# A change to a kernel

A Trainium2 kernel in raw Bass. Each change is traced through the code before it is run; then its result is given, and at the end why.

## The inputs

From the reference program:

~~~python
D_MODEL = 1024
BATCH = 1
SEQ = 256
DEPTH = 2
HEAD_DIM = 64
GDN_HEADS = 6
RET_HEADS = 4
MLSTM_HEADS = 6
GDN_WIDTH = GDN_HEADS * HEAD_DIM
RET_WIDTH = RET_HEADS * HEAD_DIM
MLSTM_WIDTH = MLSTM_HEADS * HEAD_DIM
D_MIX = GDN_WIDTH + RET_WIDTH + MLSTM_WIDTH
CONV_WIDTH = 4
CHUNK = 64
ROPE_BASE = 10000.0
N_GROUPS = 4
EXPERTS_PER_GROUP = 8
N_EXPERTS = N_GROUPS * EXPERTS_PER_GROUP
TOP_K = 2
D_EXPERT = D_MODEL // 4
EPS = 1e-6
IN_SPLITS = (3 * GDN_WIDTH, GDN_WIDTH, GDN_HEADS, GDN_HEADS,
             RET_WIDTH, RET_WIDTH, RET_WIDTH, RET_WIDTH,
             2 * MLSTM_WIDTH, MLSTM_WIDTH, MLSTM_WIDTH, MLSTM_HEADS, MLSTM_HEADS)
D_IN_PROJ = sum(IN_SPLITS)
kernel_name = 'hymba_style_gdn_retention_mlstm_hmoe'
_drawn_inputs = setup_inputs
def setup_inputs(seed: int = 0) -> dict:
    key = jax.random.key(seed)
    ks = jax.random.split(key, 24)
    f32 = jnp.float32
    L = DEPTH
    def normal(k, shape, scale):
        return scale * jax.random.normal(k, shape, f32)
    def gain(k, shape):
        return 1.0 + 0.02 * jax.random.normal(k, shape, f32)
    a_init = jax.random.uniform(ks[4], (L, GDN_HEADS), f32, 1.0, 16.0)
    dt = jnp.exp(jax.random.uniform(ks[5], (L, GDN_HEADS), f32, math.log(1e-3), math.log(1e-1)))
    dt_bias = dt + jnp.log(-jnp.expm1(-dt))
    f_bias = jnp.linspace(3.0, 6.0, MLSTM_HEADS, dtype=f32)[None, :] + normal(ks[10], (L, MLSTM_HEADS), 0.1)
    return {
        'x': normal(ks[0], (BATCH, SEQ, D_MODEL), 1.0),
        'norm_mix': gain(ks[1], (L, D_MODEL)),
        'w_in': normal(ks[2], (L, D_MODEL, D_IN_PROJ), D_MODEL ** -0.5),
        'gdn_conv': normal(ks[3], (L, CONV_WIDTH, 3 * GDN_WIDTH), CONV_WIDTH ** -0.5),
        'gdn_a_log': jnp.log(a_init),
        'gdn_dt_bias': dt_bias,
        'gdn_norm': gain(ks[6], (L, GDN_WIDTH)),
        'ret_norm': gain(ks[7], (L, RET_WIDTH)),
        'mlstm_conv': normal(ks[8], (L, CONV_WIDTH, 2 * MLSTM_WIDTH), CONV_WIDTH ** -0.5),
        'mlstm_i_bias': normal(ks[9], (L, MLSTM_HEADS), 0.1),
        'mlstm_f_bias': f_bias,
        'mlstm_norm': gain(ks[11], (L, MLSTM_WIDTH)),
        'w_out': normal(ks[12], (L, D_MIX, D_MODEL), D_MIX ** -0.5),
        'norm_ffn': gain(ks[13], (L, D_MODEL)),
        'router_group': normal(ks[14], (L, D_MODEL, N_GROUPS), D_MODEL ** -0.5),
        'router_expert': normal(ks[15], (L, D_MODEL, N_EXPERTS), D_MODEL ** -0.5),
        'router_bias': normal(ks[16], (L, N_EXPERTS), 0.01),
        'expert_gate': normal(ks[17], (L, N_EXPERTS, D_MODEL, D_EXPERT), D_MODEL ** -0.5),
        'expert_up': normal(ks[18], (L, N_EXPERTS, D_MODEL, D_EXPERT), D_MODEL ** -0.5),
        'expert_down': normal(ks[19], (L, N_EXPERTS, D_EXPERT, D_MODEL), D_EXPERT ** -0.5),
        'norm_final': gain(ks[20], (D_MODEL,)),
    }
def setup_inputs(seed=0):
    import zlib
    import numpy as np
    out = dict(_drawn_inputs(seed))
    spreads = {}
    factors = {'ret_norm': 4.353,
     'mlstm_i_bias': 64.0,
     'norm_final': 25.769,
     'gdn_norm': 8.326,
     'mlstm_norm': 3.984,
     'router_bias': 3.616,
     'norm_ffn': 2.793}
    for name, (base, spread) in spreads.items():
        noise = np.random.default_rng([zlib.crc32(name.encode()), seed]).standard_normal(out[name].shape)
        drawn = base * np.exp(spread * noise) if base else spread * noise
        out[name] = __import__('jax').numpy.asarray(drawn.astype(out[name].dtype))
    for name, factor in factors.items():
        out[name] = (out[name] * factor).astype(out[name].dtype)
    return out
~~~

## The kernel

This version passes the check below. Parts that the changes do not touch are left out, as marked.

~~~python
from contextlib import ExitStack
import math
import concourse.bass as bass
from concourse import mybir
F32 = mybir.dt.float32
BF16 = mybir.dt.bfloat16
U32 = mybir.dt.uint32
I32 = mybir.dt.int32
ALU = mybir.AluOpType
ACT = mybir.ActivationFunctionType
AX_X = mybir.AxisListType.X
P = 128
LAYERS = 2
D = 1024
T = 256
TT = T // P
KD = D // P
HD = 64
GH, RH, MH = 6, 4, 6
GP, RP, MP = GH // 2, RH // 2, MH // 2
MIX = GP + RP + MP
# ... lines 22 to 31 left out
CAP = P // 4
# ... lines 33 to 36 left out
QK_SCALE = HD ** -0.5
GW, RW, MW = GH * HD, RH * HD, MH * HD
# ... lines 39 to 49 left out
PROJ = [(("gdn", s), [(COLS * s, min(COLS, 3 * GW - COLS * s))]) for s in range(5)]
PROJ.insert(1, ("gatesT", [(C_B, 2 * GH), (C_I, 2 * MH)]))
PROJ += [(("gate", 0), [(C_Z, COLS)]), (("gate", 1), [(C_Z + COLS, P)]), (("gate", 2), [(C_RG, RW)]),
         (("gate", 3), [(C_MO, COLS)]), (("gate", 4), [(C_MO + COLS, P)])]
PROJ += [(("rqk", 0), [(C_RQ, COLS)]), (("rqk", 1), [(C_RQ + RW, COLS)])]
PROJ += [(("mv", s), [(C_MV + P * s, P)]) for s in range(2)]
PROJ += [(("mqk", s), [(C_MQ + COLS * s, COLS)]) for s in range(3)]
PROJ += [(("rv", 0), [(C_RV, RW)]), (("mv", 2), [(C_MV + 2 * P, P)])]
# ... lines 58 to 66 left out
LATE = ["before", "headsum"]
CONST = ["cum", "nsuffix"]
LEVELS = [2 ** i for i in range(1, 6)]
HALF = GH * TT * HD
NLVL = P + len(LEVELS) * HD
TRIO = GH // 2
# ... lines 73 to 81 left out
NLATE = len(LATE) * P + 32
NRW = KD * NLOG
# ... lines 84 to 94 left out
def load_plan():
# ... lines 96 to 100 left out
    for _ in range(LAYERS):
        wide = expert_slots(ring)
        turns = {b: [last.get(b)] for b in ring + wide[0:2]}
# ... lines 104 to 109 left out
            gone(wide[m % len(wide)], "moe", turns)
        loads = []
        for b in [ring[i % RING] for i in range(NMIX)] + [wide[m % len(wide)] for m in range(NMOE)]:
            landed[b] = landed.get(b, 0) + 16
            loads.append((b, turns[b].pop(0), landed[b]))
        plan.append((loads, wide[NMOE % len(wide)], last["D"][1], last["Y"][1], mixed))
        ring = sorted(ring, key=lambda b: last[b][1])
    return [p[0] for p in plan], plan[-1][1], last, [p[2] for p in plan], [p[3] for p in plan], [p[4] for p in plan]
def psum_plan():
    front = [(("gdn", 0), 4), ("ssq", 5), (("gdn", 1), 7), ("gatesT", 6), ("gates", 0), (("gdn", 2), 1), ("rows", 2), ("cols", 3)]
    front += [(("gdn", 3), 4), (("gdn", 4), 5), (("gate", 0), 6)] + [(("nrm", s), (7, 0, 1)[s]) for s in range(3)]
    front += [(("gate", 1), 1)] + [(("vt", p), (6, 2, 3)[p]) for p in range(GP)] + [(("gate", 2), 4)]
    for p, b in enumerate(((6, 2, 3, 1), (5, 6, 3, 0), (2, 4, 5, 6))):
        front += [(("kq0", 2 * p), b[0]), (("kq0", 2 * p + 1), b[1]), (("kq1", 2 * p), b[2]), (("kq1", 2 * p + 1), b[3])]
    front += [(("gate", 3), 7), (("A", 0), 1), (("A", 1), 0), (("A", 2), 3), (("gate", 4), 6)]
    inv = []
    for lev in range(1, 7):
        inv += [("W", lev, g) for g in range(2)] + [("X", lev, g) for g in range(2)]
        inv += [("Z", lev, g, j) for g in range(2) for j in range(TT)]
# ... lines 129 to 136 stand in the diff
    return front + inv + late
def trunk(nc, x_in, consts, level_masks, params, w_mix, router_w, e_gate, e_up, e_down, gain_final, row_store, out):
    loads, gain_slot, last_use, scratch_free, y_free, last_mix = load_plan()
    bank_of, uses, per_layer = {}, [0] * 8, {}
    for name, b in psum_plan():
        bank_of[name] = (b, uses[b])
        uses[b] += 1
    with ExitStack() as ctx:
        def sb(name, shape, dt=F32):
            return ctx.enter_context(nc.sbuf_tensor(name, shape, dt))
        def sem(name, each_layer=0):
            made = ctx.enter_context(nc.semaphore(name))
            per_layer[made.num] = each_layer
            return made
# ... lines 151 to 161 left out
        kqp = shared[:, o:o + 6 * T].rearrange("p (c a t) -> p c a t", c=GP, a=2)
        o += 6 * T
        kf = shared[:, o:o + 3 * T].rearrange("p (c t) -> p c t", c=GP)
# ... lines 165 to 194 left out
        late = space[:, NRW:NRW + NLATE]
        pars = space[:, NRW + NLATE:NRW + NLATE + LAYERS * NPAR].rearrange("p (l n) -> p l n", l=LAYERS)
        gffn = sb("gffn", [P, LAYERS, KD])
        ones = sb("ones", [P, P])
        epsc = sb("epsc", [P, 1])
# ... lines 200 to 219 left out
        fold = late[:, len(LATE) * P:NLATE]
# ... lines 221 to 226 left out
        def c(name):
            if name in LATE:
                return late[:, LATE.index(name) * P:(LATE.index(name) + 1) * P]
            return kept[:, KEPT.index(name), :] if name in KEPT else cst[:, CONST.index(name), :]
# ... lines 231 to 237 left out
        AE = [shared[:, HALF * i:HALF * (i + 1)] for i in range(3)] + [raw[:, HALF * i:HALF * (i + 1)] for i in range(3)]
        AE = [a.rearrange("p (m t) -> p m t", m=12) for a in AE]
# ... lines 240 to 243 left out
        sqn = xxt[:, 0:6 * T].rearrange("p (c t) -> p c t", c=6)
        rn = xxt[:, 6 * T:12 * T].rearrange("p (c t) -> p c t", c=6)
# ... lines 246 to 254 left out
        rkf = work[:, NKQ:NKQ + 512].rearrange("p (c t) -> p c t", c=RP)
# ... lines 256 to 259 left out
        gsq = late_buf[:, 1280:2048].rearrange("p (c t) -> p c t", c=GP)
        rtmp = kqp[:, 0:RP, 1, :]
        rsq = kq[:, 4096:4608].rearrange("p (c t) -> p c t", c=2)
        rrr = kq[:, 2560:3072].rearrange("p (c t) -> p c t", c=2)
# ... lines 264 to 283 left out
        ps = ctx.enter_context(nc.psum_tensor("ps", [P, 8, 512], F32))
        full = [sem(f"bank_full{b}", uses[b]) for b in range(8)]
        free = [sem(f"bank_free{b}", uses[b]) for b in range(8)]
# ... lines 287 to 299 left out
        gdn_decays_in = [sem(f"gdn_decays_in{p}", 16) for p in range(GP)]
# ... lines 301 to 306 left out
        sq_ready = sem("sq_ready", 3)
# ... lines 308 to 312 left out
        kq_ready = sem("kq_ready", GH)
        vb_ready = sem("vb_ready", 3)
        a_ready = sem("a_ready", 3)
        xt0_ready = sem("xt0_ready", 3)
        xt_ready = sem("xt_ready", 12)
        xe_ready = sem("xe_ready", 12)
        x_ready = sem("x_ready", 12)
        w_ready = sem("w_ready", 12)
# ... lines 321 to 326 stand in the diff
        partner_in = [sem(f"partner_in{a}", 64) for a in range(2)]
        rows_stored = sem("rows_stored", 32)
        decays_in = sem("decays_in", 16 * MH)
        floors_in = sem("floors_in", 16 * MH)
        rq_ready = sem("rq_ready", 2)
        val_ready = sem("val_ready", 3)
        mq_ready = sem("mq_ready", 6)
        gate_ready = sem("gate_ready", 7)
        rdec_ready = sem("rdec_ready", RH)
        p_ready = sem("p_ready", RH + MH)
# ... lines 337 to 350 left out
        sums = sem("sums")
# ... lines 352 to 397 left out
        def upto(l, s, n):
            return l * per_layer[s.num] + n
# ... lines 400 to 405 left out
        def _(sync):
            first = loads[0][0][0]
            for j in range(4):
                sync.dma_start(xT[:, 2 * j:2 * j + 2, :], x_in[:, 2 * j:2 * j + 2, :]).then_inc(x_loaded[j], 16)
                part = slice(j * SLOT // 4, (j + 1) * SLOT // 4)
# ... lines 411 to 418 left out
            for l in range(LAYERS):
# ... lines 420 to 422 left out
                for i in range(1 - l, NMIX):
# ... lines 424 to 436 left out
                    if i == 16:
                        by_pair_row = row_store[l, 2].rearrange("(p r) t -> p r t", r=32)
                        sync.wait_ge(gdn_rows_stored, upto(l, gdn_rows_stored, 16))
                        for p in range(GP):
                            sync.dma_start(KQ[:, 2 * p:2 * p + 2, 1, 0:T],
                                           row_store[l, 2, 32 * p:32 * p + 2, :].unsqueeze(0).to_broadcast([P, 2, T])).then_inc(gdn_decays_in[p], 16)
                        for a in range(2):
                            sync.dma_start(betab[64 * a:64 * a + 64, :, :],
                                           by_pair_row[:, 2 + a, :].unsqueeze(0).to_broadcast([64, GP, T])).then_inc(betas_in, 16)
                    if l == 0 and i == 2:
                        sync.dma_start(late, consts[:, NCONST:NCONST + NLATE]).then_inc(late_in, 16)
                        sync.dma_start(shapes[:, 0:NCONST], consts[:, 0:NCONST]).then_inc(const_in, 16)
                    if l and i == 5:
                        sync.wait_ge(moe_freed, scratch_free[l - 1])
                        sync.dma_start(late, consts[:, NCONST:NCONST + NLATE]).then_inc(late_in, 16)
# ... lines 452 to 454 left out
                for m in range(NMOE):
# ... lines 456 to 463 left out
                    if m == 7:
                        sync.wait_ge(mix_ready, upto(l, mix_ready, GP))
# ... lines 466 to 472 left out
                    src = (e_gate, e_up, e_down)[m % 12 // 4]
                    sync.dma_start(slot[b], src[l, 4 * (m // 12) + m % 4]).then_inc(arrived[b], 16)
# ... lines 475 to 481 left out
        def _(pool):
            pool.memset(ones[:, :], 1.0).then_inc(init_done, 1)
            pool.memset(epsc[:, :], EPS).then_inc(init_done, 1)
# ... lines 485 to 506 left out
        def _(pe):
# ... lines 508 to 511 left out
            def begin(name):
                b, n = bank_of[name]
                if n or l:
                    pe.wait_ge(free[b], upto(l, free[b], n))
                return ps[:, b, :]
            def done(ins, name):
                ins.then_inc(full[bank_of[name][0]], 1)
# ... lines 519 to 525 left out
            def release():
                if held:
                    name = held.pop()
                    b, n = bank_of[name]
                    pe.wait_ge(full[b], upto(l, full[b], n + 1))
                    pe.sem_inc(mix_freed, 2 if name == ("mv", 0) else 1)
            def tile_cm(name, ct, ks=range(KD), ready=None):
                i = SLOT_OF[name]
                if ct == 0 and ks[0] == 0:
                    begin(name)
                    have_slot(i)
                bank = ps[:, bank_of[name][0], ct * T:(ct + 1) * T]
                for k in ks:
                    if ready:
                        ready(k)
                    mm = pe.matmul(bank, slot_w(i)[:, k, ct * P:(ct + 1) * P], hT3[:, k, :], start=(k == 0), stop=(k == KD - 1))
                if ct == WIDTH[name] // P - 1 and ks[-1] == KD - 1:
                    done(mm, name)
                    release()
                    held.append(name)
            def project_cm(name):
                for ct in range(WIDTH[name] // P):
                    tile_cm(name, ct)
            for l in range(LAYERS):
# ... lines 550 to 553 left out
                bank = begin(("gdn", 0))
                if l == 0:
                    for _ in range(WARM):
                        pe.matmul(ps[:, 3, 0:P], ones[:, :], ones[:, :], start=True, stop=True)
                else:
                    have_slot(0)
                def first_tile(ct, ks):
                    for k in ks:
                        if ct == 0 and k % 2 == 0:
                            pe.wait_ge(hU_ready, upto(l, hU_ready, k // 2 + 1))
                        mm = pe.matmul(bank[:, ct * T:(ct + 1) * T], slot_w(0)[:, k, ct * P:(ct + 1) * P], hU[:, k, :],
                                       start=(k == 0 and ct == 0), stop=(k == KD - 1 and ct == 1), skip_group_check=True)
# ... lines 566 to 577 left out
                sq_bank = begin("ssq")
                pe.wait_ge(sq_summed, upto(l, sq_summed, 1))
                done(pe.matmul(sq_bank[:, 0:T], ones[:, :], sq_in[:, 0, :], start=True, stop=True), "ssq")
                done(first_tile(1, range(4 if l else 6, KD)), ("gdn", 0))
                held.append(("gdn", 0))
                tile_cm(("gdn", 1), 0, ready=lambda k: pe.wait_ge(hT_ready, upto(l, hT_ready, k + 1)))
                gbank = begin("gatesT")
                have_slot(1)
                for k in range(KD):
                    part = slice(32 * (k % 4), 32 * (k % 4) + 32)
                    mm = pe.matmul(gbank[part, 0:T], slot_w(1)[:, k, 0:32], hT3[:, k, :], start=(k < 4), stop=(k >= 4),
                                   skip_group_check=True)
                done(mm, "gatesT")
                release()
                held.append("gatesT")
                tile_cm(("gdn", 1), 1)
                gbank = begin("gates")
# ... lines 595 to 600 left out
                done(mm, "gates")
                project_cm(("gdn", 2))
# ... lines 603 to 605 left out
                bank = begin("rows")
                for j in range(TT):
                    o_ = bank[0:96, j * P:(j + 1) * P]
                    pe.matmul(o_, selin[:, 0, j, :], c("cum"), start=True, stop=(j == 0))
                    if j:
                        pe.matmul(o_, selin[:, 2, 0, :], ones[:, :], start=False, stop=True)
                for j in range(TT):
                    mm = pe.matmul(bank[0:96, T + j * P:T + (j + 1) * P], selin[:, 1, j, :], c("ident"), start=True, stop=True)
                done(mm, "rows")
                bank = begin("cols")
                pe.matmul(bank[:, 0:24], c("cum"), dpos[:, :, :].rearrange("p j c -> p (j c)"), start=True, stop=False,
                          skip_group_check=True)
                pe.matmul(bank[:, 18:24], ones[:, :], dpos[:, 0, GH:GH + MH], start=False, stop=True, skip_group_check=True)
                mm = pe.matmul(bank[:, 24:24 + GH], c("nsuffix"), dpos[:, 0, 0:GH], start=True, stop=True)
                done(mm, "cols")
# ... lines 621 to 633 stand in the diff
                    bank = begin(("vt", p))
                    for j in range(TT):
                        mm = pe.transpose(bank[:, j * P:(j + 1) * P], raw3[:, 6 + p, j * P:(j + 1) * P], c("ident"))
                    done(mm, ("vt", p))
                def scores(p):
                    pe.wait_ge(kq_in_ready, upto(l, kq_in_ready, p + 1))
                    for a in range(2):
                        bank = begin(("kq0", 2 * p + a))
                        done(pe.matmul(bank[:, :], kf[half(a), p, 0:P], kqp[half(a), p, :, :], start=True, stop=True),
                             ("kq0", 2 * p + a))
                    for a in range(2):
                        bank = begin(("kq1", 2 * p + a))
                        done(pe.matmul(bank[:, 0:T], kf[half(a), p, P:T], kqp[half(a), p, :, P:T], start=True, stop=True),
                             ("kq1", 2 * p + a))
                def turn_scores(g):
                    bank = begin(("A", g))
# ... lines 650 to 653 left out
                    done(mm, ("A", g))
                tile_cm(("gate", 2), 0)
                scores(0)
                tile_cm(("gate", 2), 1)
                scores(1)
                tile_cm(("gate", 3), 0)
                scores(2)
                turn_scores(0)
                tile_cm(("gate", 3), 1)
                turn_scores(1)
                turn_scores(2)
                project_cm(("gate", 4))
                def beside(name, parts):
                    i = SLOT_OF[name]
                    n = WIDTH[name]
                    bank = ps[:, bank_of[name][0], :]
                    if parts[0] == 0:
                        begin(name)
# ... lines 672 to 678 left out
                    if parts[-1] == 7:
                        done(mm, name)
                        release()
                        held.append(name)
                def transpose_even(lev, g):
                    bank = begin(("X", lev, g))
# ... lines 685 to 687 left out
                    done(mm, ("X", lev, g))
                def filler(lev, behind):
                    if lev < 5:
                        tile_cm(("rqk", lev // 3), (lev - 1) % 2, range(4 * behind, 4 * behind + 4))
                    else:
                        j = lev - 5
                        bank = begin(("mv", 0)) if j == 0 and behind == 0 else ps[:, bank_of[("mv", 0)][0], :]
                        i = SLOT_OF[("mv", behind)]
# ... lines 696 to 700 left out
                        if behind:
                            release()
                            if j:
                                done(mm, ("mv", 0))
                                held.append(("mv", 0))
                for lev in range(1, 7):
                    for g in range(2):
                        bank = begin(("W", lev, g))
# ... lines 709 to 713 left out
                        for i, h in enumerate(range(TRIO * g, TRIO * g + TRIO)):
                            for j in range(TT):
                                mm = pe.matmul(bank[half(j), i * HD:(i + 1) * HD], AE[lev - 1][:, 2 * h + j, :],
                                               columns(XT[:, 2 * h + j, :], lev, 1), start=True, stop=True)
                        done(mm, ("W", lev, g))
# ... lines 719 to 721 left out
                    rows_ = HD if lev == 6 else P
                    for g in range(2):
                        z = [begin(("Z", lev, g, j)) for j in range(TT)]
                        pe.wait_ge(w_ready, upto(l, w_ready, 2 * (lev - 1) + g + 1))
                        pe.wait_ge(x_ready, upto(l, x_ready, 2 * (lev - 1) + g + 1))
                        for i, h in enumerate(range(TRIO * g, TRIO * g + TRIO)):
                            for j in range(TT):
                                mm = pe.matmul(z[j][0:rows_, i * HD:(i + 1) * HD], XC[half(j), h, 0:rows_], WC[half(j), h, :],
                                               start=True, stop=True)
                                if i == TRIO - 1:
                                    done(mm, ("Z", lev, g, j))
                    filler(lev, 1)
                tile_cm(("mqk", 0), 0)
                bank = begin("u1")
                pe.wait_ge(xt_ready, upto(l, xt_ready, 12))
                pe.wait_ge(vb_ready, upto(l, vb_ready, 3))
                for h in range(GH):
                    mm = pe.matmul(bank[:, h * HD:(h + 1) * HD], XT[:, 2 * h, :], vb[:, 0, h * HD:(h + 1) * HD],
                                   start=True, stop=True)
                done(mm, "u1")
                tile_cm(("mqk", 0), 1)
                bank = begin("t1")
                pe.wait_ge(u_ready, upto(l, u_ready, 1))
                for h in range(GH):
                    mm = pe.matmul(bank[:, h * HD:(h + 1) * HD], KQ[:, h, 0, P:2 * P], vb[:, 0, h * HD:(h + 1) * HD],
                                   start=True, stop=True)
                done(mm, "t1")
                tile_cm(("mqk", 1), 0)
                bank = begin("u2")
                pe.wait_ge(t1_ready, upto(l, t1_ready, 1))
                for h in range(GH):
                    mm = pe.matmul(bank[:, h * HD:(h + 1) * HD], XT[:, 2 * h + 1, :], vb[:, 1, h * HD:(h + 1) * HD],
                                   start=True, stop=True)
                done(mm, "u2")
                def pair_out(bank, c0, value, weights):
                    for a in range(2):
                        pe.matmul(bank[half(a), c0:c0 + T], value(a, 0), weights[a][:, 0:T], start=True, stop=False)
                    for a in range(2):
                        mm = pe.matmul(bank[half(a), c0 + P:c0 + T], value(a, 1), weights[a][:, T:384], start=False, stop=True)
                    return mm
                def head(of, p):
                    return lambda a, j: of[:, j, (2 * p + a) * HD:(2 * p + a + 1) * HD]
                def head_norm(cidx, src):
# ... lines 765 to 770 stand in the diff
                    pe.matmul(bank[:, 0:T], rkf[r_, h // 2, 0:P], kqp[r_, h // 2, 0, :], start=True, stop=True)
                    done(pe.matmul(bank[:, T:384], rkf[r_, h // 2, P:T], kqp[r_, h // 2, 0, P:T], start=True, stop=True), ("rs", h))
                def m_scores(p):
                    for a in range(2):
                        bank = begin(("ms", 2 * p + a))
                        pe.matmul(bank[:, 0:T], kf[half(a), p, 0:P], kqp[half(a), p, 1, :], start=True, stop=True)
                        done(pe.matmul(bank[:, T:384], kf[half(a), p, P:T], kqp[half(a), p, 1, P:T], start=True, stop=True),
                             ("ms", 2 * p + a))
                def m_out(p):
                    bank = begin(("o", 5 + p))
                    pe.wait_ge(p_ready, upto(l, p_ready, RH + 2 * p + 2))
                    pair_out(bank, 0, head(vm, p), [mprob[:, 2 * p, :], mprob[:, 2 * p + 1, :]])
                    done(pair_out(bank, T, lambda a, j: ones[:, 0:64],
                                  [mprob[:, 2 * p, :], mprob[:, 2 * p + 1, :]]), ("o", 5 + p))
                tile_cm(("mqk", 1), 1)
                pe.wait_ge(u_ready, upto(l, u_ready, 2))
                for p in range(GP):
                    bank = begin(("o", p))
                    done(pair_out(bank, 0, head(vb, p), [KQ[:, 2 * p, 1, :], KQ[:, 2 * p + 1, 1, :]]), ("o", p))
                pe.wait_ge(rq_ready, upto(l, rq_ready, 2))
# ... lines 791 to 798 stand in the diff
                pe.wait_ge(val_ready, upto(l, val_ready, 2))
                for p in range(RP):
                    bank = begin(("o", 3 + p))
                    pe.wait_ge(p_ready, upto(l, p_ready, 2 * p + 2))
                    done(pair_out(bank, 0, head(vr, p), rprob[2 * p:2 * p + 2]), ("o", 3 + p))
                pe.wait_ge(mq_ready, upto(l, mq_ready, 4))
                m_scores(0)
                release()
# ... lines 807 to 814 stand in the diff
                def project_out(n, ks):
                    b = bank_of[("wo", n)][0]
                    for k in ks:
                        have_slot(NPROJ + k // 2)
                        w = slot[loads[l][NPROJ + k // 2][0]][:, k % 2 * D + n * COLS:k % 2 * D + (n + 1) * COLS]
                        for i in range(2):
                            mm = pe.matmul(ps[:, b, i * T:(i + 1) * T], w[:, i * P:(i + 1) * P], mixT[:, k, :],
                                           start=(k == 0 and i == 0), stop=(k == KD - 1 and i == 1), skip_group_check=True)
# ... lines 823 to 825 left out
                def weights_read(turn, n):
                    pe.wait_ge(wo_read, upto(l, wo_read, turn))
                    pe.sem_inc(mix_freed, n)
                def buffers_read(name, n):
                    b, u = bank_of[name]
                    pe.wait_ge(full[b], upto(l, full[b], u + 1))
                    pe.sem_inc(mix_freed, n)
                def begin_out(n):
                    begin(("wo", n))
                    return project_out(n, range(GP))
                pe.wait_ge(mix_ready, upto(l, mix_ready, GP))
                begin_out(2)
                buffers_read(("ms", 5), 3)
# ... lines 839 to 844 left out
                head_norm(5, msq[:, 0, :])
                begin_out(1).then_inc(wo_read, 1)
                pe.wait_ge(mix_ready, upto(l, mix_ready, GP + RP))
                buffers_read(("o", 7), 3)
                head_norm(6, msq[:, 1, :])
# ... lines 850 to 853 left out
                head_norm(7, msq[:, 2, :])
# ... lines 855 to 862 left out
                def logits(n):
                    b = bank_of["logits"][0]
                    pe.wait_ge(x_mixed, upto(l, x_mixed, n + 1))
                    for k in (2 * n, 2 * n + 1):
                        for j in range(TT):
                            mm = pe.matmul(ps[:, b, j * T:j * T + COPIES * NLOG], xT[:, k, j * P:(j + 1) * P],
                                           rws[:, k:k + 1, :].to_broadcast([P, COPIES, NLOG]),
                                           start=(k == 0 and j == 0), stop=(k == KD - 1 and j == TT - 1), skip_group_check=True)
                    return mm
                for n in range(D // COLS):
                    done(project_out(n, [6, 7]), ("wo", n))
                    if n == 0:
                        weights_read(3, 1)
                    if n == 2:
                        begin("logits")
# ... lines 878 to 882 left out
                done(logits(3), "logits")
                bank = begin("nsum")
                pe.wait_ge(x_summed, upto(l, x_summed, 1))
                for j in range(TT):
                    mm = pe.matmul(bank[:, j * P:(j + 1) * P], hT3[:, 0, j * P:(j + 1) * P], ones[:, :], start=True, stop=True)
                done(mm, "nsum")
                for j in range(TT):
                    for half_ in range(2):
                        bank = begin(("xt", 2 * j + half_))
                        for kk in range(4):
                            mm = pe.matmul(bank[:, kk * P:(kk + 1) * P], xT[:, half_ * 4 + kk, j * P:(j + 1) * P], c("ident"),
                                           start=(kk == 0), stop=(kk == 3), skip_group_check=True)
                        done(mm, ("xt", 2 * j + half_))
                bank = begin("rank")
                pe.wait_ge(mask_ready, upto(l, mask_ready, 1))
                pe.matmul(bank[:, 0:64], c("before"), pick[:, 0, :, :], start=True, stop=False, skip_group_check=True)
                pe.matmul(bank[:, 32:96], ones[:, :], pick[:, 0, 0:1, :].to_broadcast([P, 2, EXPERTS]), start=False, stop=False,
                          skip_group_check=True)
                mm = pe.matmul(bank[:, 64:96], ones[:, :], pick[:, 0, 1, :], start=False, stop=True, skip_group_check=True)
                done(mm, "rank")
                b, u = bank_of["rank"]
                pe.wait_ge(full[b], upto(l, full[b], u + 1))
                pe.sem_inc(mix_freed, 1)
                for b in (4, 6, 7):
                    pe.wait_ge(free[b], upto(l, free[b], uses[b]))
# ... lines 908 to 919 left out
                b = bank_of["rank"][0]
                pe.wait_ge(free[b], upto(l, free[b], uses[b]))
                pe.wait_ge(routed, upto(l, routed, 1))
                for q in range(QUADS):
# ... lines 924 to 929 left out
                    with pe.Fori(0, nv) as r:
                        n = rounds_done(pe, rounds)
                        for m in range(2):
                            for i in range(4):
# ... lines 934 to 936 left out
                                for k in (2 * i, 2 * i + 1):
                                    for e in range(4):
                                        c0 = (k % 2 * 4 + e) * DE
                                        mm = pe.matmul(ps[32 * e:32 * e + 32, 5 + m, 0:DE], hq[:, k, 32 * e:32 * e + 32],
                                                       w[:, c0:c0 + DE], start=(k == 0), stop=(k == KD - 1), skip_group_check=True)
# ... lines 942 to 954 left out
                        def down(h, f):
                            w = slot_of(8 + 2 * h + f)
                            for e in range(4):
                                mm = pe.matmul(ps[32 * e:32 * e + 32, 5 + h, :], hmT[:, f, 32 * e:32 * e + 32],
                                               w[:, e * 512:(e + 1) * 512], start=(f == 0), stop=(f == 1), skip_group_check=True)
                            mm.then_inc(slot_done, 1)
                        def scatter(h, part):
                            if l + 1 < LAYERS:
                                for k in (4 * h + 2 * part, 4 * h + 2 * part + 1):
                                    mm = pe.matmul(ps[:, k // 2, k % 2 * T:(k % 2 + 1) * T], ysb[:, h, k % 4 * P:(k % 4 + 1) * P],
                                                   PwT[:, 0:T], start=False, stop=False, skip_group_check=True)
                            else:
                                j = 1 - part
                                mm = pe.matmul(ps[:, 2 * j + h, :], PwT[:, j * P:(j + 1) * P], ysb[:, h, :],
                                               start=False, stop=False, skip_group_check=True)
# ... lines 970 to 982 left out
        def _(act):
# ... lines 984 to 987 left out
            def link(ins):
                chain[0] += 1
                ins.then_inc(act_chain, 1)
                act.wait_ge(act_chain, chain[0])
            def get(name):
                b, n = bank_of[name]
                act.wait_ge(full[b], upto(l, full[b], n + 1))
                return ps[:, b, :]
            def conv_in(name, tiles, cin, i0):
                bank = get(name)
                for n_, _ in enumerate(tiles):
# ... lines 999 to 1001 left out
                    ins = act.activation(cin[:, i % 3, 3:3 + T], bank[:, n_ * T:(n_ + 1) * T], ACT.Copy)
                    link(ins)
                    act.sem_inc(cin_ready, 1)
                act.sem_inc(free[bank_of[name][0]], 1)
            def gates(s):
                bank = get(("gate", s))
# ... lines 1008 to 1011 left out
                act.sem_inc(free[bank_of[("gate", s)][0]], 1)
# ... lines 1013 to 1015 left out
            for l in range(LAYERS):
# ... lines 1017 to 1028 left out
                bank = get("ssq")
                link(act.activation(rstd_row[:, :], bank[:, 0:T], ACT.Ln, scale=1.0 / D, bias=epsc[:, :]))
                act.sem_inc(free[bank_of["ssq"][0]], 1)
                act.activation(rstd_row[:, :], rstd_row[:, :], ACT.Exp, scale=-0.5).then_inc(rstd_ready, 1)
                act.wait_ge(par_in, 16 * (l + 1))
                act.activation(ea[:, :], pv(l, "a_log", 0, GH), ACT.Exp).then_inc(gates_e, 1)
                act.wait_ge(gates_z, upto(l, gates_z, 1))
                link(act.activation(sp[:, 2, :, :], sp[:, 1, :, :], ACT.Exp, scale=-1.0))
                act.activation(sp[:, 3, :, :], sp[:, 2, :, :], ACT.Ln, bias=1.0).then_inc(gates_e, 1)
                act.wait_ge(gates_col, upto(l, gates_col, 1))
                act.activation(beta[:, :, :], sp[:, 0, :, 0:GH], ACT.Exp).then_inc(gates_e, 1)
# ... lines 1040 to 1042 left out
                conv_in(("gdn", 1), (2, 3), cin_g, 2)
                for t in (0, 1):
                    convolved(t)
                conv_in(("gdn", 2), (4, 5), cin_g, 4)
                for t in (2, 3, 4, 5):
                    convolved(t)
                act.wait_ge(raw_ready, upto(l, raw_ready, 6))
                for s in range(3):
                    act.activation(sqn[:, 2 * s:2 * s + 2, :], raw3[:, 2 * s:2 * s + 2, :], ACT.Square).then_inc(sq_ready, 1)
                conv_in(("gdn", 3), (6, 7), cin_g, 6)
                conv_in(("gdn", 4), (8,), cin_g, 8)
                for t in (6, 7, 8):
                    convolved(t)
                if l == 0:
                    act.wait_ge(const_in, 16)
# ... lines 1058 to 1065 stand in the diff
                act.wait_ge(betas_in, upto(l, betas_in, 32))
                for p in range(GP):
                    act.activation(betab[:, p, :], betab[:, p, :], ACT.Exp).then_inc(beta_ready, 1)
                gates(1)
                for h in range(GH):
                    act.wait_ge(earg_ready, upto(l, earg_ready, h + 1))
                    act.activation(KQ[:, h, 1, :], KQ[:, h, 1, :], ACT.Exp).then_inc(e_ready, 1)
                gates(2)
                get(("kq1", GH - 1))
                for g in range(3):
                    bank = get(("A", g))
                    own = bank.rearrange("p (m t) -> p m t", m=4)
                    for lev in range(1, 7):
                        ins = act.activation(AE[lev - 1][:, 4 * g:4 * g + 4, :].rearrange("p m t -> p (m t)"), columns(own, lev, 0), ACT.Copy)
                    link(ins)
                    act.sem_inc(a_ready, 1)
                    act.sem_inc(free[bank_of[("A", g)][0]], 1)
                gates(3)
                def rotary_in(a):
                    bank = get(("rqk", a))
                    link(act.activation(rraw[a], bank.rearrange("p (c t) -> p c t", c=2), ACT.Copy))
                    act.sem_inc(rraw_ready, 1)
                    act.sem_inc(free[bank_of[("rqk", a)][0]], 1)
                def values(name, dst):
                    bank = get(name)
                    n = T if name == ("mv", 0) else WIDTH[name]
                    link(act.activation(dst, bank[:, 0:TT * n].rearrange("p (j c) -> p j c", j=TT), ACT.Copy))
                    act.sem_inc(val_ready, 1)
                    act.sem_inc(free[bank_of[name][0]], 1)
                for lev in range(1, 7):
# ... lines 1096 to 1102 left out
                    for g in range(2):
                        bank = get(("X", lev, g))
                        link(act.activation(XC[:, TRIO * g:TRIO * g + TRIO, :], bank[:, 0:TRIO * P], ACT.Copy))
                        act.sem_inc(x_ready, 1)
                        act.sem_inc(free[bank_of[("X", lev, g)][0]], 1)
                    if lev == 1:
                        gates(4)
                        act.activation(mixT[:, 5:8, :], mixT[:, 5:8, :], ACT.Tanh, scale=0.5).then_inc(gate_ready, 1)
# ... lines 1111 to 1116 left out
                    if lev == 6:
                        values(("mv", 0), vm[:, :, 0:2 * P])
                def mlstm_in(s):
                    conv_in(("mqk", s), (0, 1), cin_m, 9 + 2 * s)
                def solved(i, name):
                    bank = get(name)
                    link(act.activation(vb[:, i, :], bank[:, 0:GW], ACT.Copy))
                    act.sem_inc(u_ready, 1)
                    act.sem_inc(free[bank_of[name][0]], 1)
# ... lines 1126 to 1130 left out
                def out_rr(cidx, dst):
                    bank = get(("on", cidx))
                    link(act.activation(dst, bank[:, 0:T], ACT.Ln, scale=1.0 / HD, bias=epsc[:, :]))
                    act.sem_inc(free[bank_of[("on", cidx)][0]], 1)
                    act.activation(dst, dst, ACT.Exp, scale=-0.5).then_inc(o_rr_ready, 1)
                for p in range(GP):
                    bank = get(("o", p))
                    act.activation(gsq[:, p, :], bank[:, 0:T], ACT.Square).then_inc(o_sq_ready, 1)
# ... lines 1139 to 1146 stand in the diff
                    dst = kqp[:, t, 1, :] if t < MP else kf[:, t - MP, :]
                    act.activation(dst, src, ACT.Silu).then_inc(mq_ready, 1)
                def m_weights(p):
                    for h in (2 * p, 2 * p + 1):
                        act.wait_ge(earg_ready, upto(l, earg_ready, GH + h + 1))
                        act.activation(mprob[:, h, :], mprob[:, h, :], ACT.Exp).then_inc(e_ready, 1)
                def m_floor(p):
                    act.activation(mem[p], mem[p], ACT.Exp, scale=-1.0).then_inc(floor_ready, 1)
                def m_abs(p):
                    bank = get(("o", 5 + p))
                    act.activation(mden[:, p, :], bank[:, T:2 * T], ACT.Abs).then_inc(em_ready, 1)
                def m_square(p):
                    act.wait_ge(o_sq_in, upto(l, o_sq_in, p + 1))
                    act.activation(msq[:, p, :], mh[:, p, :], ACT.Square).then_inc(o_sq_ready, 1)
# ... lines 1161 to 1166 left out
                act.wait_ge(floors_in, upto(l, floors_in, 16 * MH))
                for p in range(MP):
                    m_floor(p)
                values(("rv", 0), vr[:, :, :])
                for p in range(MP):
                    m_weights(p)
                values(("mv", 2), vm[:, :, 2 * P:3 * P])
# ... lines 1174 to 1181 stand in the diff
                m_square(1)
                m_abs(2)
                out_rr(5, mrr[:, 0, :])
                m_square(2)
                out_rr(6, mrr[:, 1, :])
                out_rr(7, mrr[:, 2, :])
                for n in range(4):
                    act.wait_ge(x_mixed, upto(l, x_mixed, n + 1))
                    act.activation(hT3[:, 2 * n:2 * n + 2, :], xT[:, 2 * n:2 * n + 2, :], ACT.Square).then_inc(x_squared, 1)
                bank = get("nsum")
                link(act.activation(ss[:, 2:4], bank[:, 0:TT * P:P], ACT.Ln, scale=1.0 / D, bias=epsc[:, :]))
                act.sem_inc(free[bank_of["nsum"][0]], 1)
                act.activation(ss[:, 4:6], ss[:, 2:4], ACT.Exp, scale=-0.5).then_inc(rstd_ready, 1)
                act.wait_ge(rstd_ready, upto(l, rstd_ready, 2))
                for j in range(TT):
                    get(("xt", 2 * j + 1))
                    b = bank_of[("xt", 2 * j)][0]
                    act.activation(xn3[:, j, :], ps[:, b:b + 2, :].rearrange("p b n -> p (b n)"), ACT.Copy,
                                   scale=ss[:, 4 + j:5 + j]).then_inc(xn_ready, 1)
                    act.wait_ge(xn_ready, upto(l, xn_ready, j + 1))
                    act.sem_inc(free[b], 1)
                    act.sem_inc(free[b + 1], 1)
# ... lines 1204 to 1206 left out
                act.activation(rt[:, 0, 24:28], rt[:, 0, 20:24], ACT.Exp, scale=ss[:, 4:5])
                act.activation(rt[:, 1, 24:28], rt[:, 1, 20:24], ACT.Exp, scale=ss[:, 5:6]).then_inc(route_exp, 1)
                act.wait_ge(route_in, upto(l, route_in, 2))
                act.activation(rt[:, :, 60:61], rt[:, :, 59:60], ACT.Exp).then_inc(route_exp, 1)
# ... lines 1211 to 1236 left out
            for i, j in enumerate((1, 0)):
# ... lines 1238 to 1241 left out
                act.activation(ss[:, j:j + 1], ss[:, 6 + j:7 + j], ACT.Ln, scale=1.0 / D, bias=ss[:, 2 + j:3 + j]).then_inc(final_sq, 1)
                act.wait_ge(final_sq, 2 * i + 4)
                act.activation(ss[:, 4 + j:5 + j], ss[:, j:j + 1], ACT.Exp, scale=-0.5).then_inc(final_rstd, 1)
            act.wait_ge(final_rstd, 2)
            act.wait_ge(gained_half, 2)
            act.activation(fin[:, 0, 0:512], fin[:, 0, 0:512], ACT.Copy, scale=ss[:, 4:5]).then_inc(out_first, 1)
# ... lines 1248 to 1250 left out
        def _(dve):
# ... lines 1252 to 1256 left out
            def link(ins):
                chain[0] += 1
                ins.then_inc(dve_chain, 1)
                dve.wait_ge(dve_chain, chain[0])
            def get(name):
                b, n = bank_of[name]
                dve.wait_ge(full[b], upto(l, full[b], n + 1))
                return ps[:, b, :]
            def free_(name):
                dve.sem_inc(free[bank_of[name][0]], 1)
# ... lines 1267 to 1282 left out
            for l in range(LAYERS):
# ... lines 1284 to 1286 left out
                if l == 0:
                    for j in range(4):
                        ks = slice(2 * j, 2 * j + 2)
# ... lines 1290 to 1327 left out
                bias = pv(l, "bias3", 0, 24).unsqueeze(1).to_broadcast([P, TT, 24])
# ... lines 1329 to 1446 left out
                for lev in range(1, 7):
                    for g in range(2):
                        bank = get(("W", lev, g))
                        w = WC[:, TRIO * g:TRIO * g + TRIO, :]
                        src = bank[:, 0:TRIO * HD].rearrange("p (h t) -> p h t", h=TRIO)
# ... lines 1452 to 1481 left out
                def head_result(cidx, src, rr):
                    dve.wait_ge(o_rr_ready, upto(l, o_rr_ready, cidx + 1))
# ... lines 1484 to 1591 left out
                def select(q4, ids, n):
                    for j in range(TT):
                        rkq = sel[:, 0, j, q4].unsqueeze(2).to_broadcast([P, 4, CAP])
                        ins = TTn(Psel[:, j, :].rearrange("p (e s) -> p e s", e=4), ids.unsqueeze(1).to_broadcast([P, 4, CAP]),
                                  rkq, ALU.is_equal)
                    ins.then_inc(psel_ready, 1)
                def weigh(q4, n):
                    dve.wait_ge(psel_ready, n * 2 + 1)
                    for j in range(TT):
                        wq = sel[:, 1, j, q4].unsqueeze(2).to_broadcast([P, 4, CAP])
                        ins = TTn(Pwt[:, j, :].rearrange("p (e s) -> p e s", e=4),
                                  Psel[:, j, :].rearrange("p (e s) -> p e s", e=4), wq, ALU.mult)
                    ins.then_inc(psel_ready, 1)
                def selected(n, halves=range(2)):
                    for half in halves:
                        dve.wait_ge(gath_full, n * 2 + half + 1)
                        TTn(hq[:, half * 4:half * 4 + 4, :], ps[:, 4 + 3 * half, :].rearrange("p (k s) -> p k s", k=4),
                            gq[:, half * 4:half * 4 + 4].unsqueeze(2).to_broadcast([P, 4, P]), ALU.mult).then_inc(hq_ready, 1)
# ... lines 1610 to 1674 left out
    row, col = i[:, None], i[None, :]
    tiles = {
        "ident": row == col, "cum": row <= col, "nsuffix": -1.0 * (row > col),
        "before": row < col, "headsum": row // HD == col // HD,
    }
# ... lines 1680 to 1685 left out
    tiles = {n: a.astype(np.float32) for n, a in tiles.items()}
# ... lines 1687 to 1699 left out
    for half in range(2):
# ... lines 1701 to 1737 left out
~~~

## The check

Each version is built for the chip and then run in the instruction-level simulator with its race detector on. The run must end, and the outputs must be finite and agree with the reference within bounds. A version can fail by a data race, a semaphore race, a deadlock, NaN or inf, wrong values, a read of memory that it has not written, or a refusal by the build. The simulator fills memory that was never written with NaN and refuses most reads of bytes that still belong to an earlier tile. The race detector takes semaphore waits and drains, with what follows from them, as order. Queue order serves between TensorE's matmuls and transposes, except in the row-tile case below; on another engine it does not order a compute instruction's write after an earlier compute instruction's read, whatever the distance. It also counts as data races, when nothing orders them, two engines on one PSUM bank and 32-partition quadrant, reads included; two matmuls from different row tiles of one tiling mode into one bank and quadrant; and two Pool instructions in which different Q7 cores both read or both write the same 16 partitions, the cores being counted from each operand's start partition. A wait on an engine's compute instruction covers its earlier compute instructions. Most reads of SBUF or PSUM bytes last written under another tensor's name are refused, padding included.

## Change 1, to the kernel above

~~~diff
--- before.py
+++ after.py
@@ -129,8 +129,8 @@
     inv = [(name, (i + 2) % 6) for i, name in enumerate(inv)]
     inv += [(("rqk", 0), 7), (("rqk", 1), 6), (("mv", 0), 7)]
     late = [(("mqk", 0), 2), ("u1", 3), ("t1", 6), (("mqk", 1), 4), ("u2", 5)] + [(("o", p), (3, 1, 0)[p]) for p in range(GP)]
-    late += [(("rs", h), (2, 6, 7, 5)[h]) for h in range(RH)] + [(("mqk", 2), 4)] + [(("on", p), (2, 6, 7)[p]) for p in range(GP)]
-    late += [(("rv", 0), 3), (("mv", 2), 4), (("o", 3), 5), (("o", 4), 7), (("ms", 0), 6), (("ms", 1), 2), (("on", 3), 0), (("on", 4), 1)]
+    late += [(("rs", h), (2, 6, 7, 5)[h]) for h in range(RH)] + [(("mqk", 2), 4)] + [(("on", 0), 2), (("on", 2), 7)]
+    late += [(("rv", 0), 3), (("mv", 2), 4), (("o", 3), 5), (("o", 4), 7), (("ms", 0), 6), (("ms", 1), 2), (("on", 3), 0)]
     late += [(("ms", 2), 3), (("ms", 3), 4), (("ms", 4), 0), (("ms", 5), 1), (("wo", 2), 2), (("o", 5), 6), (("wo", 3), 3), (("o", 6), 7)]
     late += [(("wo", 0), 0), (("o", 7), 5), (("on", 5), 4), (("wo", 1), 1), (("on", 6), 6), (("on", 7), 7)]
     late += [("logits", 4), ("nsum", 6), ("rank", 5)] + [(("xt", i), i) for i in range(4)]
@@ -321,6 +321,7 @@
         u_ready = sem("u_ready", 2)
         t1_ready = sem("t1_ready", 1)
         o_sq_ready = sem("o_sq_ready", MIX)
+        head_logs = sem("head_logs", 15)
         o_sq_in = sem("o_sq_in", MP)
         o_rr_ready = sem("o_rr_ready", MIX)
         rraw_ready = sem("rraw_ready", 2)
@@ -621,13 +622,20 @@
                 project_cm(("gdn", 3))
                 project_cm(("gdn", 4))
                 tile_cm(("gate", 0), 0)
+                def half(a):
+                    return slice(64 * a, 64 * a + 64)
+                def head_sums(bank, src):
+                    for t in range(2):
+                        for a in range(2):
+                            to = half(a if t == 0 else 1 - a)
+                            mm = pe.matmul(bank[to, t * T:(t + 1) * T], ones[half(a), 0:HD], src[half(a), t, :], start=True, stop=True,
+                                           skip_group_check=True)
+                    return mm
                 for s in range(3):
                     bank = begin(("nrm", s))
                     pe.wait_ge(sq_ready, upto(l, sq_ready, s + 1))
-                    done(pe.matmul(bank[:, :], c("headsum"), sqn[:, 2 * s:2 * s + 2, :], start=True, stop=True), ("nrm", s))
+                    done(head_sums(bank, sqn[:, 2 * s:2 * s + 2, :]), ("nrm", s))
                 tile_cm(("gate", 0), 1)
-                def half(a):
-                    return slice(64 * a, 64 * a + 64)
                 project_cm(("gate", 1))
                 pe.wait_ge(raw_ready, upto(l, raw_ready, 9))
                 for p in range(GP):
@@ -765,6 +773,10 @@
                     bank = begin(("on", cidx))
                     pe.wait_ge(o_sq_ready, upto(l, o_sq_ready, cidx + 1))
                     done(pe.matmul(bank[:, 0:T], c("headsum"), src, start=True, stop=True), ("on", cidx))
+                def two_head_norms(cidx, src):
+                    bank = begin(("on", cidx))
+                    pe.wait_ge(o_sq_ready, upto(l, o_sq_ready, cidx + 2))
+                    done(head_sums(bank, src), ("on", cidx))
                 def r_scores(h):
                     bank = begin(("rs", h))
                     r_ = half(h % 2)
@@ -791,8 +803,8 @@
                 for h in range(RH):
                     r_scores(h)
                 tile_cm(("mqk", 2), 0)
-                for p in range(GP):
-                    head_norm(p, gsq[:, p, :])
+                two_head_norms(0, gsq[:, 0:2, :])
+                head_norm(2, gsq[:, 2, :])
                 tile_cm(("mqk", 2), 1)
                 beside(("rv", 0), range(8))
                 beside(("mv", 2), range(8))
@@ -807,8 +819,7 @@
                 pe.wait_ge(floors_in, upto(l, floors_in, 16 * MH))
                 pe.wait_ge(earg_ready, upto(l, earg_ready, GH + MH))
                 pe.sem_inc(mix_freed, 2)
-                for p in range(RP):
-                    head_norm(3 + p, rsq[:, p, :])
+                two_head_norms(3, rsq[:, 0:2, :])
                 for p in (1, 2):
                     pe.wait_ge(mq_ready, upto(l, mq_ready, 4 + p))
                     m_scores(p)
@@ -1058,8 +1069,11 @@
                 act.preload_act_table_set(LN_EXP)
                 for s in range(3):
                     bank = get(("nrm", s))
-                    ins = act.activation(rn[:, 2 * s:2 * s + 2, :], bank[:, :], ACT.Ln, bias=epsc[:, :])
-                    link(ins)
+                    act.activation(rn[:, 2 * s, :], bank[:, 0:T], ACT.Ln, bias=epsc[:, :]).then_inc(head_logs, 1)
+                    for a in range(2):
+                        act.activation(rn[64 * a:64 * a + 64, 2 * s + 1, :], bank[64 - 64 * a:128 - 64 * a, T:2 * T], ACT.Ln,
+                                       bias=epsc[64 - 64 * a:128 - 64 * a, :]).then_inc(head_logs, 1)
+                    act.wait_ge(head_logs, upto(l, head_logs, 3 * s + 3))
                     act.sem_inc(free[bank_of[("nrm", s)][0]], 1)
                     act.activation(rn[:, 2 * s:2 * s + 2, :], rn[:, 2 * s:2 * s + 2, :], ACT.Exp, scale=-0.5).then_inc(rn_ready, 1)
                 gates(0)
@@ -1139,8 +1153,17 @@
                 for h in range(RH):
                     lgam = math.log(1.0 - 2.0 ** (-5.0 - h))
                     act.activation(rprob[h], dist[:, :], ACT.Exp, scale=lgam).then_inc(rdec_ready, 1)
-                for p in range(GP):
-                    out_rr(p, gsq[:, p, :])
+                def two_out_rr(cidx, dst, turn):
+                    bank = get(("on", cidx))
+                    act.activation(dst[:, 0, :], bank[:, 0:T], ACT.Ln, scale=1.0 / HD, bias=epsc[:, :]).then_inc(head_logs, 1)
+                    for a in range(2):
+                        act.activation(dst[64 * a:64 * a + 64, 1, :], bank[64 - 64 * a:128 - 64 * a, T:2 * T], ACT.Ln, scale=1.0 / HD,
+                                       bias=epsc[64 - 64 * a:128 - 64 * a, :]).then_inc(head_logs, 1)
+                    act.wait_ge(head_logs, upto(l, head_logs, 9 + 3 * turn))
+                    act.sem_inc(free[bank_of[("on", cidx)][0]], 1)
+                    act.activation(dst, dst, ACT.Exp, scale=-0.5).then_inc(o_rr_ready, 2)
+                two_out_rr(0, gsq[:, 0:2, :], 1)
+                out_rr(2, gsq[:, 2, :])
                 def mlstm_silu(t):
                     act.wait_ge(conv_ready, upto(l, conv_ready, 9 + t + 1))
                     src = acc_m[:, t % 4, :]
@@ -1174,8 +1197,7 @@
                 for p in range(RP):
                     bank = get(("o", 3 + p))
                     act.activation(rsq[:, p, :], bank[:, 0:T], ACT.Square).then_inc(o_sq_ready, 1)
-                for p in range(RP):
-                    out_rr(3 + p, rrr[:, p, :])
+                two_out_rr(3, rrr[:, 0:2, :], 2)
                 m_abs(0)
                 m_square(0)
                 m_abs(1)
~~~

### Trace

1. Hunks in order.
 - `psum_plan`: drops `("on", 1)` on bank 6 and `("on", 4)` on bank 1. `("on", 0)` stays on bank 2, `("on", 2)` on 7 and `("on", 3)` on 0.
 - New semaphore `head_logs`, 15 per layer.
 - PE: `half` moves up, and the new `head_sums` issues four K=64 matmuls into one bank. It replaces the one `c("headsum")` matmul for `("nrm", s)` on banks 7, 0, 1.
 - PE: new `two_head_norms`, waiting `o_sq_ready` at `cidx + 2`.
 - PE: `head_norm(0)` and `head_norm(1)` become one call on `gsq[:, 0:2, :]`.
 - PE: `head_norm(3)` and `head_norm(4)` become one call on `rsq[:, 0:2, :]`.
 - ACT: the `nrm` Ln becomes three activations, two of which move data between partition halves, with `head_logs` counts.
 - ACT: new `two_out_rr` on `gsq`, bank 2.
 - ACT: `two_out_rr` on `rrr`, bank 0.

2. Bank plan. Bank use numbers come from `bank_of[name] = (b, uses[b])`, and `full`/`free` take `uses[b]` per layer, so the removed entries renumber both sides. Does anything visible still name `("on", 1)` or `("on", 4)`? The PE calls are now cidx 0, 2, 3, 5, 6, 7, and the ACT calls are the same set. On bank 6 the order becomes `("rs", 1)`, `("ms", 0)`; on bank 1 it becomes `("o", 1)`, `("ms", 5)`. Each `begin` waits `free[b]` for the preceding use, which was freed in the passing code before the removed use could begin. The counts stay whole. This closes for the printed lines; DVE's `head_result` uses `o_rr_ready`, not the bank.

3. `head_logs` counts. For `nrm`, each s issues 1 + 2 = 3 increments. The waits are 3, 6, 9 for s = 0, 1, 2. `two_out_rr(…, 1)` waits 9 + 3 = 12 and `two_out_rr(…, 2)` waits 15. The constant is 15, so layer 1 starts from 15 through `upto`. All increments and waits are on ACT and each wait equals the number issued so far, so no different set of increments can meet it. This closes.

4. `o_rr_ready` and `o_sq_ready`. `o_rr_ready` receives 2 (cidx 0), 1 (cidx 2), 2 (cidx 3), 1, 1, 1 = 8 = `MIX`. `head_result` waits `cidx + 1`, and the value jumps 0 to 2, so cidx 0 and 1 both pass after the whole Exp. `two_head_norms(0)` waits `o_sq_ready` 2, which follows the Squares of p = 0 and 1. `two_head_norms(3)` waits 5, which needs both `rsq` Squares. Could a circular wait arise? The three `gsq` Squares are issued before the first `get(("on", 0))`, and both `rsq` Squares before `get(("on", 3))`. No cycle.

5. Overwrite of `gsq`. `two_out_rr(0, …)` writes `gsq[:, 0:2, :]`, which the PE reads in `head_sums`. The `get(("on", 0))` waits `full[2]`, incremented by the last matmul of the four. The Trainium skill's TensorE page states that matmuls complete in program order, so the earlier three reads are finished. `gsq[:, 2, :]` is a separate slice. This closes.

6. Values. For t = 0, a: `to = half(a)`, columns 0:256, sum of `src[half(a), 0]`; `bank[:, 0:T]` then reads straight. For t = 1: a = 0 goes to `half(1)` and a = 1 to `half(0)`, columns 256:512. ACT with a = 0 writes `rn[0:64, 2*s+1]` from `bank[64:128, T:2*T]`, the sum of source half 0. With a = 1 it writes 64:128 from 0:64, the sum of half 1. The bias starts at the same partition as the input. The result equals the `headsum` product. Every output slice has its own `start=True` matmul and nothing accumulates, so clearing the bits harms nothing. Values close.

7. Legality. Operands `ones[half(a), 0:HD]` and `src[half(a), t, :]` start at 0 or 64, both K = 64; outputs start at 0 or 64 with M = 64. The outputs are 256 fp32 columns, inside one bank. These are ordinary start partitions for 64×64 tiles. `ones` is written by the Pool memset and already read by the `ssq` matmul. ACT starts are 0 and 64 with 64 channels. No refusal is visible.

8. Row tiles. The row tile comes from where the inputs start and the column tile from where the output starts. For s = 0, bank 7, the issue order is:
 - t = 0, a = 0: row tile 0, partitions 0:64, columns 0:256
 - t = 0, a = 1: row tile 64, partitions 64:128, columns 0:256
 - t = 1, a = 0: row tile 0, partitions 64:128, columns 256:512
 - t = 1, a = 1: row tile 64, partitions 0:64, columns 256:512

 Do two different row tiles meet in one bank and quadrant? Yes. Quadrants 0 and 1 of bank 7 are written by row tile 0 in the first matmul and by row tile 64 in the fourth; quadrants 2 and 3 are written by row tile 64 in the second and row tile 0 in the third. The columns are disjoint, but the Trainium skill's PSUM page says the collision is by bank × quadrant, whatever the columns, and that different row tiles may not access one bank at the same time, the software being left to keep them apart.

9. Is anything ordering them? Between the four matmuls there is no `wait_ge` and no drain; the only increment is `done(...)` on the last one. In-order completion does not remove the overlap: the check accepts TensorE queue order "except across row tiles". The second and third matmuls are even adjacent, with different row tiles and the same output half.

10. Does another printed K = 64 matmul pair already share a bank across row tiles? `scores` puts a = 0 and a = 1 in separate banks, `m_scores` likewise, and `Z` uses `z[j]` per row half. `pair_out` and `W` split only the output, with full-height inputs. So the new routine is the first printed pattern with both row tiles in the same quadrants.

11. The same pattern repeats for s = 1 (bank 0), s = 2 (bank 1), and for `("on", 0)` on bank 2 and `("on", 3)` on bank 0.

12. Weighing. Counts, bank numbering, values and operand shapes close. The crossed destination `half(a if t == 0 else 1 - a)` makes an unordered pair of row tiles in one bank and quadrant on every schedule, first met at `("nrm", 0)` in layer 0. The forecast is a data race of the PSUM bank kind, reported before any output is compared.

Verdict before the run: it fails with a data race (chance of passing: 4 in 100).

### Result

The version failed with a data race.

~~~text
PsumBankConflict: PSUM bank conflict (core 0): PE WRITE(ps) and the earlier PE WRITE(ps) both use PSUM bank 7, partitions 64-95, and nothing orders them: the earlier instruction is PE instruction #117 and engine PE is only synchronized with PE instructions through #99. PSUM collision: two Tensor Engine matmuls from different row tiles (stationary operands at SBUF partitions 64 and 0, tiling mode 64x64) write the same PSUM bank quadrant (partitions 64-127 and 64-127) without ordering. The PE array runs different row tiles of one tiling mode concurrently; on trn2 this is NRT error 1004 (PSUM_COLLISION) at 4 or more fp32 columns per matmul and silently wrong sums at 1-2 columns.
Prior Instruction I-1803 :  PE Matmult out=[dt.float32@ps_set+265728:[[4096, 64], [1, 256]]] in=[dt.float32@space_set+978688:[[15104, 64], [1, 256]], dt.float32@ones_set+8192:[[128, 64], [1, 64]]] start_tensor_calc=True stop_tensor_calc=True tile_size=(64, 64) tile_position=(64, 64) 
Current Instruction I-1804 :  PE Matmult out=[dt.float32@ps_set+265984:[[4096, 64], [1, 256]]] in=[dt.float32@space_set+12288:[[15104, 64], [1, 256]], dt.float32@ones_set:[[128, 64], [1, 64]]] start_tensor_calc=True stop_tensor_calc=True tile_size=(64, 64) tile_position=(0, 64) 
~~~

## Trying a fix

Steps 8 and 9 found this fault. The message's stationary operands at partitions 64 and 0 are the second and third matmuls of `head_sums` for `("nrm", 0)`: both write partitions 64-127 of bank 7, in columns 0:256 and 256:512. The shared routine also serves `("on", 0)` and `("on", 3)`.

~~~diff
--- before.py
+++ after.py
@@ -628,5 +628,5 @@
                     for t in range(2):
                         for a in range(2):
-                            to = half(a if t == 0 else 1 - a)
+                            to = half(a)
                             mm = pe.matmul(bank[to, t * T:(t + 1) * T], ones[half(a), 0:HD], src[half(a), t, :], start=True, stop=True,
                                            skip_group_check=True)
@@ -1072,6 +1072,6 @@
                     act.activation(rn[:, 2 * s, :], bank[:, 0:T], ACT.Ln, bias=epsc[:, :]).then_inc(head_logs, 1)
                     for a in range(2):
-                        act.activation(rn[64 * a:64 * a + 64, 2 * s + 1, :], bank[64 - 64 * a:128 - 64 * a, T:2 * T], ACT.Ln,
-                                       bias=epsc[64 - 64 * a:128 - 64 * a, :]).then_inc(head_logs, 1)
+                        act.activation(rn[64 * a:64 * a + 64, 2 * s + 1, :], bank[64 * a:64 * a + 64, T:2 * T], ACT.Ln,
+                                       bias=epsc[64 * a:64 * a + 64, :]).then_inc(head_logs, 1)
                     act.wait_ge(head_logs, upto(l, head_logs, 3 * s + 3))
                     act.sem_inc(free[bank_of[("nrm", s)][0]], 1)
@@ -1158,6 +1158,6 @@
                     act.activation(dst[:, 0, :], bank[:, 0:T], ACT.Ln, scale=1.0 / HD, bias=epsc[:, :]).then_inc(head_logs, 1)
                     for a in range(2):
-                        act.activation(dst[64 * a:64 * a + 64, 1, :], bank[64 - 64 * a:128 - 64 * a, T:2 * T], ACT.Ln, scale=1.0 / HD,
-                                       bias=epsc[64 - 64 * a:128 - 64 * a, :]).then_inc(head_logs, 1)
+                        act.activation(dst[64 * a:64 * a + 64, 1, :], bank[64 * a:64 * a + 64, T:2 * T], ACT.Ln, scale=1.0 / HD,
+                                       bias=epsc[64 * a:64 * a + 64, :]).then_inc(head_logs, 1)
                     act.wait_ge(head_logs, upto(l, head_logs, 9 + 3 * turn))
                     act.sem_inc(free[bank_of[("on", cidx)][0]], 1)
~~~

With `to = half(a)`, row tile 0 writes only partitions 0:64 and row tile 64 only 64:128, for both columns ranges, so no quadrant meets two row tiles. Both ACT readers take the second sum and bias from the same half, which keeps the values. Matmul, semaphore and bank counts stay. The remaining risk is an ordering in left-out lines that the dropped uses of banks 6 and 1 supplied; the free waits of banks 7, 2 and 0 likely cover it. Chance of passing: 90 in 100.

The patched version passed the check.

The pass confirms that one row tile per output half ends the conflict in the three `nrm` banks and at `("on", 0)` and `("on", 3)`; the patched version was not run on a chip. It cures the fault and adds no wait. It gives up the crossed destination: the t = 0 and t = 1 matmuls of one half now use the same 64×64 tile of the array. The forecast's "likely cover it" guessed at left-out lines.

## Why change 1 failed

The deciding rule is on the Trainium skill's PSUM page and in the message: different row tiles may not write one bank × quadrant at the same time, even in disjoint columns. TensorE queue order does not cover it. The replaced code used one full-height `c("headsum")` matmul, a single row tile, so queue order was enough. A chip would be harmed: the page measured error 1004 at four or more fp32 columns, and these matmuls have 256.

The trace in hindsight. Steps 8 and 9 decided it. Step 2 leans on left-out lines when it says of `head_result` that it uses "`o_rr_ready`, not the bank": no line of that function's bank use is printed. The patched version keeps the jump of `o_rr_ready` by 2, the `head_logs` total of 15 and the dropped uses of banks 6 and 1, so the check accepts those parts. It no longer has activations that cross partition halves, so its pass does not test them. The same sharing that step 11 names for banks 0, 1, 2 and 0 was not reached by the failing run; the patched version has it nowhere in these sums.

To carry over. When a full-height matmul is split into pieces from different row tiles, list for each piece the input start (row tile), output partitions and bank. Two row tiles of one tiling mode in one bank and quadrant need separate banks, a wait or an explicit drain between them, or destinations that keep each row tile to its own quadrants, even with disjoint columns.
